# A change to a kernel

A Trainium2 kernel in raw Bass. Each change is traced through the code before it is run; then its result is given, and at the end why.

## The inputs

From the reference program:

~~~python
D_MODEL = 2048
BATCH = 1
SEQ = 256
DEPTH = 1
HEAD_DIM = 64
N_MIX_HEADS = D_MODEL // HEAD_DIM
A_HEADS = 3 * N_MIX_HEADS // 8
B_GROUPS = N_MIX_HEADS // 4
C_HEADS = N_MIX_HEADS - A_HEADS - B_GROUPS
A_WIDTH = A_HEADS * HEAD_DIM
B_WIDTH = B_GROUPS * HEAD_DIM
C_WIDTH = C_HEADS * HEAD_DIM
D_MIX = A_WIDTH + B_WIDTH + C_WIDTH
DILATED_PATTERNS = ((128, 1), (512, 4), (2048, 16))
BLOCK = 128
REL_BUCKETS = 32
REL_MAX_DISTANCE = 2048
CHUNK = 128
W_LORA = 64
A_LORA = 64
G_LORA = 256
C_LORA = W_LORA + A_LORA + G_LORA
C_IN_COLS = 3 * C_WIDTH + C_LORA
RWKV_GN_EPS = 64e-5
MEM_TOKENS = 256
MEM_HEADS = 4
MEM_HEAD_DIM = 128
MEM_INNER = MEM_HEADS * MEM_HEAD_DIM
D_FF = 5632
CONV_WIDTH = 3
IN_COLS = 3 * A_WIDTH + 2 * B_WIDTH + C_IN_COLS
NORM_EPS = 1e-6
NEG_INF = -1e30
DEPTH_2 = 2
GRID_W = 64
CTX_LEN = 256
D_MIX_2 = D_MODEL
D_CONV = D_MIX_2 // 4
D_ATTN = D_MIX_2 // 2
D_POOL = D_MIX_2 // 4
N_HEADS = 8
V_DIM = D_ATTN // N_HEADS
QK_DIM = V_DIM // 2
def setup_inputs(seed=0):
    out = dict(first_inputs(seed))
    for name, value in second_inputs(seed + 1).items():
        if name != "x":
            out[name + "_2"] = value
    return out
def setup_inputs(seed=0):
    import zlib
    import numpy as np
    out = dict(_drawn_inputs(seed))
    spreads = {}
    factors = {'rwkv_a0': 2.91,
     'rwkv_k_k': 38.327,
     'rwkv_ln_bias': 8.0,
     'ffn_conv_b': 6.769,
     'ctx_2': 4.477,
     'c_ctx_2': 2.921,
     'lam_q1_2': 8.0,
     'lam_k1_2': 8.0,
     'lam_q2_2': 64.0,
     'lam_k2_2': 64.0,
     'subln_g_2': 57.28,
     'pool_scale_2': 46.123}
    for name, (base, spread) in spreads.items():
        noise = np.random.default_rng([zlib.crc32(name.encode()), seed]).standard_normal(out[name].shape)
        drawn = base * np.exp(spread * noise) if base else spread * noise
        out[name] = jnp.asarray(drawn.astype(out[name].dtype))
    for name, factor in factors.items():
        out[name] = (out[name] * factor).astype(out[name].dtype)
    return out
~~~

## The kernel

This version passes the check below. Parts that the changes do not touch are left out, as marked.

~~~python
import math
from contextlib import ExitStack
import numpy as np
import concourse.bass as bass
from concourse import mybir
F32 = mybir.dt.float32
ACT = mybir.ActivationFunctionType
ALU = mybir.AluOpType
AX = mybir.AxisListType
P = 128
T = 256
D = 2048
KC = D // P
# ... lines 14 to 17 left out
FT = FF // P
HALF = FT // 2
MEM_HEADS = 4
HEADS2 = 8
SLOTS = 4
SLOT = HALF * P
RMS1_EPS, GN_EPS, RMS2_EPS, LN2_EPS = 1e-6, 64e-5, 1e-5, 1e-5
# ... lines 25 to 30 left out
TILE0, SLAB0 = {}, {}
_t = _s = 0
for _name, _nt, _ns in STAGES:
    TILE0[_name], SLAB0[_name] = _t, _s
# ... lines 35 to 89 left out
def build(nc, d):
    with ExitStack() as ctx:
# ... lines 92 to 94 left out
        arena = ctx.enter_context(nc.sbuf_tensor("arena", [P, SIZE], F32))
        bk = [ctx.enter_context(nc.psum_tensor(f"bank{i}", [P, 512], F32)) for i in range(8)]
        class Area:
            def __init__(self, start, size):
                self.start, self.at, self.end = start, start, start + size
            def take(self, n):
                self.at += n
                assert self.at <= self.end, (self.at, self.end)
                return arena[:, self.at - n:self.at]
        def tiles(ap, n=T):
            return ap.rearrange("p (t n) -> p t n", n=n)
        whole = Area(0, SIZE)
        ring = whole.take(SLOTS * SLOT)
        x_all, h_all, y_all = whole.take(2 * KC * T), whole.take(2 * KC * T), whole.take(2 * KC * T)
        Z_AT = whole.at
        z_all = whole.take(48 * T)
        slot = [ring[:, i * SLOT:(i + 1) * SLOT] for i in range(SLOTS)]
        X, H, Y = ([tiles(a[:, s * KC * T:(s + 1) * KC * T]) for s in range(2)] for a in (x_all, h_all, y_all))
        H2 = h_all.rearrange("p (s t n) -> p t s n", s=2, n=T)
# ... lines 114 to 119 left out
        def vec(name):
            o, n = VOFF[name]
            return vecs[:, o:o + n]
        MOD = whole.take(96 * 2).rearrange("p (t s) -> p t s", s=2)
        lam = whole.take(16)
# ... lines 125 to 127 left out
        w_in_slot = [sem(f"w_in_slot{i}") for i in range(SLOTS)]
        gemm_done, gemm_free = sem("gemm_done"), sem("gemm_free")
# ... lines 130 to 132 left out
        h_ready, y_ready, x_ready = sem("h_ready"), sem("y_ready"), sem("x_ready")
        named = {}
        def S(name):
            if name not in named:
                named[name] = sem(name)
            return named[name]
        class Chain:
# ... lines 140 to 145 left out
            def loop(self, i, per):
                self.base, self.i, self.per, self.n = self.base + self.n, i, per, 0
            def end(self, times):
                assert self.n == self.per, f"{self.n} steps in the loop's body, {self.per} said"
                self.base, self.i, self.n = self.base + self.per * times, None, 0
# ... lines 151 to 161 left out
        def at(view, i):
            if isinstance(i, int):
                return view[:, i, :]
            return view[:, bass.ds(i, 1), :].rearrange("p a n -> p (a n)")
# ... lines 166 to 210 left out
        cv = [f1.take(T) for _ in range(4)]
        gl = [f1.take(T) for _ in range(2)]
        c_rows = h_all[:, KC * T:].rearrange("p (s k) -> p s k", s=2)
        mod_w = [y_all[:, KC * T + n * D:KC * T + (n + 1) * D] for n in range(2)]
        mod_junk = x_all[:, KC * T:KC * T + D]
        macc = f1.take(8)
# ... lines 217 to 227 stand in the diff
        d_p = [hh.take(512) for _ in range(4)]
# ... lines 229 to 238 stand in the diff
            for dst, src in ((kbase, d["k_base"]), (vecs, d["vecs"]), (x_all[:, 0:KC * T], d["xT"])):
                sp.dma_start(dst, src).then_inc(loaded, 16)
            WEIGHTS = {"in1": "w_in", "out1": "w_out", "kv": "w_kv", "q": "w_q", "wo": "w_o",
                       "up": "w_up", "down": "w_down", "in20": "w_in2", "out20": "w_out2", "in21": "w_in2",
# ... lines 243 to 247 left out
            for name, nt, ns in STAGES:
                src, s0, t0 = d[WEIGHTS[name]], SLAB0[name], TILE0[name]
                off = ns if name in ("in21", "out21") else 0
                size = src.shape[2]
                def load(k, at):
                    sp.dma_start(slot[(s0 + k) % SLOTS][:, 0:size],
                                 src[at, :, :].rearrange("a p n -> p (a n)") if not isinstance(at, int) else src[at, :, :]
                                 ).then_inc(w_in_slot[(s0 + k) % SLOTS], 16)
                def one(k):
                    if s0 + k >= SLOTS:
                        sp.wait_ge(gemm_done, used[s0 + k - SLOTS])
# ... lines 259 to 262 left out
                if full >= 2:
                    with sp.Fori(0, full) as i:
                        for j in range(SLOTS):
                            sp.wait_ge(gemm_done, i * (SLOTS * nt // ns if nt != 47 else SLOTS) + used[s0 + j])
# ... lines 267 to 272 left out
            sp.dma_start(d["out"], x_all[:, 0:KC * T]).then_inc(S("stored"), 16)
            sp.wait_ge(S("stored"), 16)
        @block.gpsimd
        def _(pool):
            def load(dst, src, name):
                pool.dma_start(dst, src).then_inc(S(name), 16)
# ... lines 279 to 294 left out
            pool.wait_ge(gemm_done, TILE0["kv"] + TILES["kv"])
# ... lines 296 to 299 left out
            with pool.Fori(0, 47) as i:
                for n in range(2):
                    pool.wait_ge(S("mod_used"), i * 2 + (n + 1))
                    pool.dma_start(mod_w[n], d["w_mod"][bass.ds(i * 2 + (n + 2), 1), :, :].rearrange("a p n -> p (a n)")
                                   ).then_inc(S(f"mod_slot{n}"), 16)
            pool.wait_ge(S("mod_used"), 96)
# ... lines 306 to 315 stand in the diff
            sums, all_sums = [0], [0]
            def colsum(buf, n, width, after=None):
                if all_sums[0]:
                    pe.wait_ge(S("sum_read"), all_sums[0])
                all_sums[0] += 1
                if after:
                    pe.wait_ge(gemm_free, TILE0[after] + TILES[after])
# ... lines 323 to 328 left out
            def gemm(name, rhs, width, chunks=KC, first=0, n=None):
                n = TILES[name] if n is None else n
                t0, s0 = TILE0[name] + first, SLAB0[name] + first
                def tile(j, i):
                    s = s0 + j
                    pe.wait_ge(w_in_slot[s % SLOTS], (i + (s // SLOTS + 1)) * 16)
                    if not (isinstance(i, int) and t0 + 4 * i + j < 2):
                        pe.wait_ge(gemm_free, i * 4 + (t0 + j - 1))
                    w = slot[s % SLOTS]
                    for k in range(chunks):
                        last = mm(bk[(t0 + j) % 2][:, 0:width], w[:, k * P:(k + 1) * P], rhs(k),
                                  start=(k == 0), stop=(k == chunks - 1))
                    last.then_inc(gemm_done, 1)
                if t0 < 2:
                    for j in range(4):
                        tile(j, 0)
                    t0, s0, n = t0 + 4, s0 + 4, n - 4
                turns(pe, n, tile)
# ... lines 347 to 351 left out
            mm(bk[3][:, 0:4], ones, lam[:, 0:4], start=True, stop=True).then_inc(S("lam_mm"), 1)
            colsum(H[0], KC, T)
            pe.wait_ge(h_ready, 1)
# ... lines 355 to 390 left out
            for g in range(8):
                ct, o = g // 2, 64 * (g % 2)
# ... lines 393 to 397 left out
            with pe.Fori(0, C_TILES) as i:
# ... lines 399 to 490 left out
                mm(bk[5][:, 0:T], head_ones, bonus, start=True, stop=True).then_inc(S("rw_yi"), 1)
                pe.wait_ge(S("gn"), i * 2 + 1)
                mm(bk[2][:, 0:T], head_ones, yy, start=True, stop=True).then_inc(S("gn_sum"), 1)
                pe.wait_ge(S("gn"), i * 2 + 2)
                mm(bk[3][:, 0:T], head_ones, tmp, start=True, stop=True).then_inc(S("gn_sum"), 1)
# ... lines 496 to 498 left out
            pe.wait_ge(y_ready, 1)
            gemm("out1", lambda k: Y[0][:, k, :], T)
            pe.wait_ge(h_ready, 2)
# ... lines 502 to 504 left out
            pe.wait_ge(h_ready, 3)
# ... lines 506 to 525 left out
            for n in range(16):
                s = SLAB0["wo"] + n // 4
                pe.wait_ge(w_in_slot[s % SLOTS], 16 * (s // SLOTS + 1))
                pe.wait_ge(gemm_free, TILE0["wo"] + n - 1)
# ... lines 530 to 532 left out
                last.then_inc(gemm_done, 1)
            colsum(H[0], KC, T, "wo")
            colsum(H[0], KC, T)
            pe.wait_ge(h_ready, 4)
            gemm("up", lambda k: H[0][:, k, :], T)
            pe.wait_ge(S("f_act"), FT + 1)
            def down(j, i):
                s = SLAB0["down"] + 2 * j
                pe.wait_ge(gemm_free, i * 2 + (TILE0["down"] + j - 1))
                for half in range(2):
                    pe.wait_ge(w_in_slot[(s + half) % SLOTS], (i + ((s + half) // SLOTS + 1)) * 16)
                    for k in range(HALF):
                        last = mm(bk[(TILE0["down"] + j) % 2][:, 0:T], slot[(s + half) % SLOTS][:, k * P:(k + 1) * P],
                                  Z[:, half * HALF + k, :], start=(half == 0 and k == 0), stop=(half == 1 and k == HALF - 1))
# ... lines 547 to 602 stand in the diff
                w = 512 if layer == 0 else T
                src = X2 if layer == 0 else X[0]
                colsum(src, KC, w)
                colsum(H2 if layer == 0 else H[0], KC, w)
        @block.scalar
        def _(act):
# ... lines 609 to 614 left out
            def root(w=T):
                std()
                f(stat[:, 0:w], stat[:, 0:w], ACT.Sqrt).then_inc(std_ready, 1)
            def evac(name, dst, func=ACT.Copy, width=T, first=0, n=None, squares=None, view=None):
                n = TILES[name] if n is None else n
                t0 = TILE0[name] + first
                def tile(j, i):
                    act.wait_ge(gemm_done, i * 4 + (t0 + j + 1))
                    b = bk[(t0 + j) % 2][:, 0:width]
                    if view:
                        b = b.rearrange("p (s n) -> p s n", n=view)
                    last = f(dst(i * 4 + j), b, func)
                    if squares is not None:
                        last = f(at(squares, i * 4 + j), b, ACT.Square)
                    last.then_inc(gemm_free, 1)
                turns(act, n, tile)
            act.wait_ge(loaded, 48)
            f(h_all[:, 0:KC * T], x_all[:, 0:KC * T], ACT.Square).then_inc(sq_ready, 1)
            act.wait_ge(S("lam_mm"), 1)
            f(lam[:, 4:8], bk[3][:, 0:4], ACT.Exp).then_inc(S("lam_exp"), 1)
            root()
            evac("in1", lambda t: at(Z, t))
            act.wait_ge(gemm_free, TILE0["in1"] + 47)
            act.sem_inc(S("a_out"), 1)
            with act.Fori(0, A_TILES) as i:
                act.copy(at_v, at(Z, i + 2 * A_TILES)).then_inc(S("a_v"), 1)
                act.wait_ge(S("a_vt"), i + 1)
                act.copy(at_vt, bk[4][:, 0:T].rearrange("p (t n) -> p t n", n=P)).then_inc(S("a_vtok"), 1)
# ... lines 643 to 648 left out
                for hd in range(2):
                    act.wait_ge(S("a_pt"), i * 2 + (hd + 1))
                    act.copy(at_pt[hd], bk[5 + hd][:, 0:384]).then_inc(S("a_ptok"), 1)
                act.wait_ge(S("a_o"), i + 1)
                act.copy(at(Y[0], i), bk[7][:, 0:T]).then_inc(S("a_out"), 1)
# ... lines 654 to 702 left out
            f(h_all[:, 0:KC * T], x_all[:, 0:KC * T], ACT.Square).then_inc(sq_ready, 1)
            root()
            evac("q", lambda t: at(Z, t + 24))
            act.wait_ge(gemm_free, TILE0["q"] + 4)
            act.sem_inc(S("c_out"), 1)
            with act.Fori(0, MEM_HEADS) as i:
                act.wait_ge(S("c_out"), i + 1)
                act.copy(c_q, at(Z, i + 24))
                act.copy(c_v, at(Z, i + 20)).then_inc(S("c_stage"), 1)
                act.wait_ge(S("c_vt"), i + 1)
                act.copy(c_vt, bk[3][:, 0:T].rearrange("p (t n) -> p t n", n=P)).then_inc(S("c_vtok"), 1)
                act.wait_ge(S("c_max"), i + 1)
                for t in range(2):
                    last = f(c_p[:, t, :], bk[2][:, t * T:(t + 1) * T], ACT.Exp, scale=P ** -0.5,
                             bias=c_nm[:, t:t + 1], accum_out=c_den[:, t:t + 1])
                last.then_inc(S("c_exp"), 1)
                act.wait_ge(S("c_pt"), i + 1)
                act.copy(c_pt.rearrange("p t n -> p (t n)"), bk[4][:, :]).then_inc(S("c_ptok"), 1)
                act.wait_ge(S("c_o"), i + 1)
                act.copy(at(Y[0], i), bk[5][:, 0:T]).then_inc(S("c_out"), 1)
            for n in range(16):
                act.wait_ge(gemm_done, TILE0["wo"] + n + 1)
                b = bk[(TILE0["wo"] + n) % 2][:, 0:T]
                act.copy(Z[:, n, :], b)
                f(H[0][:, n, :], b, ACT.Square).then_inc(gemm_free, 1)
            root()
            act.wait_ge(x_ready, 2)
            f(h_all[:, 0:KC * T], x_all[:, 0:KC * T], ACT.Square).then_inc(sq_ready, 1)
            root()
            act.wait_ge(S("c_loaded"), 32)
            f(h_all[:, KC * T:], h_all[:, KC * T:], ACT.Silu).then_inc(S("c_silu"), 1)
            convf = vec("convf").rearrange("p (t w) -> p t w", w=4)
            def up(j, i):
                if j == 0:
                    act.wait_ge(S("f_act"), i * 2 + 1)
                act.wait_ge(gemm_done, i * 4 + (TILE0["up"] + j + 1))
# ... lines 739 to 741 left out
                if j % 2:
                    act.wait_ge(gemm_free, i * 4 + (TILE0["up"] + j))
# ... lines 744 to 747 left out
            for layer in range(2):
                name, w = f"in2{layer}", 512 // (layer + 1)
                ns = 2 - layer
                def z_to(o, width):
                    return lambda t: at(Z5[:, :, 0:width], t + o)
                def y_to(o):
                    if ns == 2:
                        return lambda t: (Y2[:, t + o] if isinstance(t, int) else
# ... lines 756 to 801 stand in the diff
                for s in range(ns):
                    last = f(h_all[:, s * KC * T:(s + 1) * KC * T], x_all[:, s * KC * T:(s + 1) * KC * T], ACT.Square)
                last.then_inc(sq_ready, 1)
                root(w)
        @block.vector
        def _(dve):
# ... lines 808 to 810 left out
            def stt(out, in0, scalar, in1, op0=ALU.mult, op1=ALU.mult):
                return v.scalar_tensor_tensor(out, in0, scalar, in1, op0, op1)
            def tt(out, in0, in1, op=ALU.mult):
                return v.tensor_tensor(out, in0, in1, op)
            def ts(out, in0, s1, s2=None, op0=ALU.mult, op1=ALU.add):
                if s2 is None:
                    return v.tensor_scalar(out, in0, s1, None, op0)
                return v.tensor_scalar(out, in0, s1, s2, op0, op1)
            def wait_sum():
                counts["sum"] += 1
                dve.wait_ge(sum_ready, counts["sum"])
            def rstd(n, eps, w=T):
                wait_sum()
                ts(stat[:, 0:w], bk[7][:, 0:w], 1.0 / n, eps).then_inc(var_ready, 1)
                counts["std"] += 1
                dve.wait_ge(std_ready, counts["std"])
# ... lines 827 to 833 stand in the diff
                return last
            def add_norm(src, gain):
                rstd(D, RMS1_EPS)
                step(normed(src, src, gain, KC))
                step(tt(X[0].rearrange("p t n -> p (t n)"), X[0].rearrange("p t n -> p (t n)"),
                        src.rearrange("p t n -> p (t n)"), ALU.add))
                dve.sem_inc(x_ready, 1)
# ... lines 841 to 843 left out
            tt(lam[:, 0:4], vec("lamq"), vec("lamk")).then_inc(S("lam_prod"), 1)
# ... lines 845 to 855 left out
            normed(H[0], X[0], gains(0), KC).then_inc(h_ready, 1)
# ... lines 857 to 863 left out
            dve.sem_inc(S("sgu_masked"), 1)
            dve.wait_ge(S("G_loaded"), 16)
            dve.wait_ge(gemm_free, TILE0["in1"] + 47)
            with dve.Fori(0, A_TILES) as i:
# ... lines 868 to 880 left out
                for hd in range(2):
# ... lines 882 to 885 left out
                    ts(at_s[hd][:, T:T + P], at_s[hd][:, T:T + P], den[:, 0:1]).then_inc(S("a_p"), 1)
# ... lines 887 to 1034 left out
            with dve.Fori(0, MEM_HEADS) as i:
# ... lines 1036 to 1038 left out
                ts(c_nm, c_nm, P ** -0.5).then_inc(S("c_max"), 1)
# ... lines 1040 to 1047 left out
            normed(H[0], X[0], gains(4), KC).then_inc(h_ready, 1)
            convf = vec("convf").rearrange("p (t w) -> p t w", w=4)
            def modulation(j, i):
                dve.wait_ge(S(f"mod_slot{j % 2}"), i * 32 + (16 * (j // 2) + 16))
                for c in range(2):
                    done = S("mod_used" if c else "mod_half")
                    v.scalar_tensor_tensor(mod_junk, mod_w[j % 2], 1.0, c_rows[:, c, :], ALU.mult, ALU.mult,
                                           accum_out=macc[:, 2 * j + c:2 * j + c + 1]).then_inc(done, 1)
# ... lines 1056 to 1060 left out
            def up(j, i):
                dve.wait_ge(S("f_part"), i * 4 + (j + 1))
                par, b = at(convf, i * 4 + j), bk[(TILE0["up"] + j) % 2]
                stt(cv[j][:, 1:T], b[:, 0:T - 1], par[:, 1:2], cv[j][:, 1:T], op1=ALU.add).then_inc(S("f_tap"), 1)
                dve.wait_ge(S("f_tap"), i * 4 + (j + 1))
                stt(cv[j][:, 2:T], b[:, 0:T - 2], par[:, 0:1], cv[j][:, 2:T], op1=ALU.add).then_inc(gemm_free, 1)
                if j % 2:
                    dve.wait_ge(gemm_free, i * 4 + (TILE0["up"] + j + 1))
# ... lines 1069 to 1071 left out
            dve.sem_inc(S("f_act"), 1)
# ... lines 1073 to 1080 left out
            dve.wait_ge(S("ctx_loaded"), 16)
# ... lines 1082 to 1086 left out
            step(modulate(0, 1))
            add_norm(Y[0], gains(5))
            step(modulate(0, 0))
            dve.sem_inc(h_ready, 1)
# ... lines 1091 to 1166 stand in the diff
                for g in range(4):
                    u = pool_u[:, g, 0:ns, :]
                    step(v.tensor_copy(pd[0][:, 0:ns, 8:8 + T], u))
                    a, b = pd
                    for m in range(g + 1):
                        lo, hi = (1, 0) if m == 0 else (2 ** (m - 1), 2 ** (m - 1))
                        e = (1, 2, 4, 8)[m]
# ... lines 1174 to 1180 stand in the diff
                        dve.wait_ge(S("p_mm"), n + 1)
                        step(stt(Y[s][:, 12 + g, :], bk[2][:, 0:T], vec("pscale")[:, 4 * layer + g:4 * layer + g + 1],
                                 Y[s][:, 12 + g, :]))
                    if g < 3:
# ... lines 1185 to 1190 stand in the diff
                        z = Z5[:, t, s * T:(s + 1) * T]
                        gate = MOD[:, layer * 48 + 32 + t:layer * 48 + 33 + t, s]
                        step(ts(z, z, gate))
                        last = stt(X[s][:, t, :], X[s][:, t, :], ALPHA, z, op1=ALU.add)
                    step(last)
                dve.sem_inc(sq_ready, 1)
                wait_sum()
                mean = bk[7][:, 0:w].rearrange("p (s n) -> p s n", n=T)
# ... lines 1199 to 1201 left out
                dve.sem_inc(S("sum_read"), 1)
                dve.sem_inc(S("centred"), 1)
# ... lines 1204 to 1210 left out
                if layer == 0:
                    for s in range(2):
                        step(modulate(1, s))
                    dve.sem_inc(h_ready, 1)
            dve.sem_inc(S("result"), 1)
def tiled(w, chunks):
    k, n = w.shape
# ... lines 1218 to 1223 stand in the diff
    a = {k: np.asarray(v) for k, v in a.items()}
    f = np.float32
    zeros = np.zeros
    lam = lambda x, y: np.concatenate([np.concatenate([a[x], a[y]]).T, zeros((64, 4), f)])
    rw = np.stack([cols(p.reshape(-1)) for p in (
# ... lines 1229 to 1231 left out
    order = np.arange(88).reshape(2, 44).T.reshape(-1)
# ... lines 1233 to 1242 left out
    up = tiled(a["ffn_w_up"][0], KC)[order]
    down = tiled(a["ffn_w_down"][0], FT)
# ... lines 1245 to 1248 left out
    arrays = {
        "vecs": np.concatenate([vecs[n] for n, _ in VECS], 1),
        "xT": act(a["x"][0]), "memT": act(a["mem"][0]), "ctxT": act(a["ctx_2"][0]),
        "w_mod": a["w_mod_2"].transpose(0, 2, 1).reshape(96, P, D),
        "c_rows": np.stack([a["c_2"][0], a["c_ctx_2"]]),
# ... lines 1254 to 1260 stand in the diff
        "pool_w": a["pool_w_2"].transpose(0, 2, 1, 3).reshape(2, P, 4 * P),
        **shape_constants(),
    }
    nc = bacc.Bacc("TRN2", target_bir_lowering=False, num_devices=1)
    d = {}
    for name in arrays:
        arrays[name] = np.ascontiguousarray(arrays[name])
        d[name] = nc.dram_tensor(f"in_{name}", arrays[name].shape, F32, kind="ExternalInput").ap()
# ... lines 1269 to 1274 stand in the diff
    y = r.results[0]["out_x"]
    return y.reshape(P, KC, T).transpose(2, 1, 0).reshape(1, T, D)
~~~

## The check

Each version is built for the chip and then run in the instruction-level simulator with its race detector on. The run must end, and the outputs must be finite and agree with the reference within bounds. A version can fail by a data race, a semaphore race, a deadlock, NaN or inf, wrong values, a read of memory that it has not written, or a refusal by the build. The simulator fills memory that was never written with NaN and refuses most reads of bytes that still belong to an earlier tile.

## Change 1, to the kernel above

~~~diff
--- before.py
+++ after.py
@@ -217,11 +217,12 @@
         b2 = Area(SCR.start, SCR.end - SCR.start)
         pool_u = b2.take(4 * 512).rearrange("p (t s n) -> p t s n", s=2, n=T)
         krope = b2.take(2 * T + P)
+        conv_tap = b2.take(3)
         rope_cos, rope_sin, rope_perm = krope[:, 0:T], krope[:, T:2 * T], krope[:, 2 * T:2 * T + P]
         Z5 = tiles(z_all, 512)
-        hh = Area(SLOTS * SLOT + 2 * KC * T, 2 * KC * T)
-        kpool = tiles(hh.take(4 * T))
-        poolw = tiles(hh.take(4 * P), P)
+        hh = Area(SLOTS * SLOT, 2 * KC * T)
+        kpool = [slot[g][:, KC * P:KC * P + T] for g in range(4)]
+        poolw = [slot[g][:, KC * P + T:KC * P + T + P] for g in range(4)]
         d_q = [hh.take(T) for _ in range(2)]
         d_k, d_v, d_vt = hh.take(512), hh.take(512), tiles(hh.take(512), P)
         D_P_AT = hh.at
@@ -229,10 +230,12 @@
         d_at = tiles(hh.take(1024))
         d_sq, d_t1, d_t2 = hh.take(T), hh.take(T), hh.take(T)
         d_nm, d_den = hh.take(4), hh.take(4)
+        conv_in = tiles(hh.take(4 * 512), 512)
         PADN = T + 16
         pp = Area(D_P_AT, 2048)
         pd = [pp.take(2 * PADN).rearrange("p (s n) -> p s n", s=2) for _ in range(2)]
         pool_d = pp.take(512)
+        CALLS = [[(0, 0, 4, 4, 24), (1, 1, 2, 4, 40)], [(2, 0, 4, 8, 24)]]
         block = ctx.enter_context(nc.Block())
         @block.sync
         def _(sp):
@@ -306,10 +309,21 @@
             load(x_all[:, KC * T:], d["ctxT"], "ctx_loaded")
             pool.wait_ge(S("f_act"), FT + 1)
             load(krope, d["k_rope"], "rope_loaded")
+            pool.wait_ge(gemm_done, TILE0["down"] + 16)
+            for g in range(4):
+                load(kpool[g], d["k_pool"][:, g * T:(g + 1) * T], "pool_loaded")
+                load(poolw[g], d["pool_w"][0, :, g * P:(g + 1) * P], "pool_loaded")
             for layer in range(2):
-                pool.wait_ge(gemm_done, TILE0[f"in2{layer}"] + 56)
-                load(kpool, d["k_pool"].rearrange("p (g n) -> p g n", n=T), "pool_loaded")
-                load(poolw, d["pool_w"][layer].rearrange("p (g n) -> p g n", n=P), "pool_loaded")
+                w = (2 - layer) * KC * T
+                pool.wait_ge(h_ready, 5 + layer)
+                pool.wait_ge(S("ctx_loaded"), 16)
+                pool.dma_start(d["x_save"][:, 0:w], x_all[:, 0:w]).then_inc(S("x_saved"), 16)
+                pool.wait_ge(S("x_saved"), 16 * (layer + 1))
+                pool.wait_ge(y_ready, 2 + layer)
+                load(x_all[:, 0:w], d["x_save"][:, 0:w], "x_back")
+                if layer == 0:
+                    for g in range(4):
+                        load(poolw[g], d["pool_w"][1, :, g * P:(g + 1) * P], "pool_loaded")
         @block.tensor
         def _(pe):
             mm = nc.tensor.matmul
@@ -547,56 +561,80 @@
                 last.then_inc(gemm_done, 1)
             turns(pe, 16, down, unit=2)
             colsum(H[0], KC, T, "down")
-            def diff_attention(call, s):
-                keys = 4 if s == 0 else 2
-                with pe.Fori(0, HEADS2) as i:
+            def two_heads(i, name, layer, call, s, keys, beside, first):
+                width = 512 // (layer + 1)
+                rhs = (lambda k: H2[:, k]) if layer == 0 else (lambda k: H[0][:, k, :])
+                def projection():
+                    for j in range(beside):
+                        t, sl = TILE0[name] + first + j, SLAB0[name] + first + j
+                        pe.wait_ge(w_in_slot[sl % SLOTS], (i * (beside // SLOTS) + (sl // SLOTS + 1)) * 16)
+                        pe.wait_ge(gemm_free, i * beside + (t - 1))
+                        for k in range(KC):
+                            last = mm(bk[t % 2][:, 0:width], slot[sl % SLOTS][:, k * P:(k + 1) * P], rhs(k),
+                                      start=(k == 0), stop=(k == KC - 1))
+                            if k == KC - 1:
+                                last.then_inc(gemm_done, 1)
+                            if k % 4 == 3:
+                                yield
+                quarters = projection()
+                def beside_it(n):
+                    for _ in range(n * beside // 4):
+                        next(quarters)
+                for hd in range(2):
+                    n = i * 2 + (call * HEADS2 + hd + 1)
+                    pe.wait_ge(S("d_stage"), n)
                     if s == 0:
-                        pe.wait_ge(S("d_stage"), i + (call * HEADS2 + 1))
-                        mm(bk[2][:, 0:T], rope_perm, Z5[:, bass.ds(i, 1), 0:T].rearrange("p a n -> p (a n)"), start=True, stop=True)
-                        mm(bk[2][:, T:2 * T], rope_perm, Z5[:, bass.ds(i + 8, 1), 0:T].rearrange("p a n -> p (a n)"),
-                           start=True, stop=True).then_inc(S("d_rot"), 1)
-                    pe.wait_ge(S("d_stage"), i + (call * HEADS2 + 1))
+                        for half, z in ((0, 0), (T, 8)):
+                            last = mm(bk[2][:, half:half + T], rope_perm,
+                                      Z5[:, bass.ds(i * 2 + (hd + z), 1), 0:T].rearrange("p a n -> p (a n)"),
+                                      start=True, stop=True)
+                        last.then_inc(S("d_rot"), 1)
                     for t in range(keys):
                         last = nc.tensor.transpose(bk[3][:, t * P:(t + 1) * P], d_v[:, t * P:(t + 1) * P], ident)
                     last.then_inc(S("d_vt"), 1)
-                    pe.wait_ge(S("d_q"), i + (call * HEADS2 + 1))
+                    beside_it(2)
+                    pe.wait_ge(S("d_q"), n)
                     for comp in range(2):
                         for qt in range(2):
                             last = mm(bk[4 + 2 * comp + qt][:, 0:keys * P], d_q[comp][:, qt * P:(qt + 1) * P],
                                       d_k[:, 0:keys * P], start=True, stop=True)
                     last.then_inc(S("d_s"), 1)
-                    pe.wait_ge(S("d_a"), i + (call * HEADS2 + 1))
-                    pe.wait_ge(S("d_vtok"), i + (call * HEADS2 + 1))
+                    beside_it(3)
+                    pe.wait_ge(S("d_a"), n)
+                    pe.wait_ge(S("d_vtok"), n)
                     for kt in range(keys):
                         for qt in range(2):
                             last = nc.tensor.transpose(bk[2 + kt // 2][:, (kt % 2) * T + qt * P:(kt % 2) * T + (qt + 1) * P],
                                                        d_p[qt][:, kt * P:(kt + 1) * P], ident)
                     last.then_inc(S("d_at"), 1)
-                    pe.wait_ge(S("d_attok"), i + (call * HEADS2 + 1))
+                    beside_it(1)
+                    pe.wait_ge(S("d_attok"), n)
                     for kt in range(keys):
                         last = mm(bk[6][:, 0:T], d_vt[:, kt, :], d_at[:, kt, :], start=(kt == 0), stop=(kt == keys - 1))
                     last.then_inc(S("d_o"), 1)
-                    pe.wait_ge(S("d_osq"), i + (call * HEADS2 + 1))
+                    beside_it(1)
+                    pe.wait_ge(S("d_osq"), n)
                     mm(bk[7][:, 0:T], ones, d_sq, start=True, stop=True).then_inc(S("d_ss"), 1)
+                    beside_it(1)
+                assert next(quarters, None) is None
             for layer in range(2):
                 name = f"in2{layer}"
                 pe.wait_ge(h_ready, 5 + layer)
                 if layer == 0:
-                    gemm(name, lambda k: H2[:, k], 512)
+                    gemm(name, lambda k: H2[:, k], 512, n=24)
                 else:
-                    gemm(name, lambda k: H[0][:, k, :], T, n=24)
-                    gemm(name, lambda k: H2[:, k], 512, first=24, n=16)
-                    gemm(name, lambda k: H[0][:, k, :], T, first=40, n=16)
+                    gemm(name, lambda k: H[0][:, k, :], T, n=8)
+                    gemm(name, lambda k: H2[:, k], 512, first=8, n=16)
                 pe.wait_ge(S("rope_loaded"), 16)
-                diff_attention(2 * layer, 0)
-                if layer == 0:
-                    diff_attention(1, 1)
-                pe.wait_ge(S("pool_loaded"), 32 * (layer + 1))
+                for call in CALLS[layer]:
+                    with pe.Fori(0, HEADS2 // 2) as i:
+                        two_heads(i, name, layer, *call)
+                pe.wait_ge(S("pool_loaded"), 128 + 64 * layer)
                 for g in range(4):
                     for s in range(2 - layer):
                         n = g * (2 - layer) + s + 8 * layer
                         pe.wait_ge(S("p_diff"), n + 1)
-                        mm(bk[2][:, 0:T], poolw[:, g, :], pool_d[:, s * T:(s + 1) * T], start=True, stop=True
+                        mm(bk[2][:, 0:T], poolw[g], pool_d[:, s * T:(s + 1) * T], start=True, stop=True
                            ).then_inc(S("p_mm"), 1)
                 pe.wait_ge(y_ready, 2 + layer)
                 gemm(f"out2{layer}", (lambda k: Y2[:, k]) if layer == 0 else (lambda k: Y[0][:, k, :]), 512 if layer == 0 else T)
@@ -756,46 +794,61 @@
                                           Y2[:, bass.ds(t + o, 1)].rearrange("p a s n -> p (a s) n"))
                     return lambda t: at(Y[0], t + o)
                 vw = T if ns == 2 else None
-                evac(name, z_to(0, w), width=w, n=12)
-                evac(name, z_to(12, w), ACT.Silu, width=w, first=12, n=4)
-                act.wait_ge(S("conv_done"), layer + 1)
-                evac(name, z_to(0, w), width=w, first=16, n=8)
-                evac(name, z_to(8, 512), width=512, first=24, n=16)
-                evac(name, y_to(4), ACT.Silu, width=w, first=40, n=8, view=vw)
-                if layer == 0:
-                    evac(name, lambda t: pool_u[:, t], width=w, first=48, n=4, view=T)
-                else:
-                    evac(name, lambda t: pool_u[:, t, 0, :], width=w, first=48, n=4)
-                evac(name, y_to(12), ACT.Silu, width=w, first=52, n=4, view=vw)
-                act.wait_ge(gemm_free, TILE0[name] + 56)
-                act.wait_ge(gemm_done, TILE0[name] + 56)
-                for call, s in (((0, 0), (1, 1)) if layer == 0 else ((2, 0),)):
-                    keys = 4 if s == 0 else 2
-                    with act.Fori(0, HEADS2) as i:
-                        o = call * HEADS2
-                        act.wait_ge(S("d_y"), i + (o + 1))
-                        if s == 0:
-                            act.copy(d_v, at(Z5, i + 16))
-                            act.copy(d_k[:, T:512], at(Z5[:, :, T:512], i + 8)).then_inc(S("d_stage"), 1)
-                        else:
-                            act.copy(d_v[:, 0:T], at(Z5[:, :, T:512], i + 16))
-                            act.copy(d_k[:, 0:T], at(Z5[:, :, T:512], i + 8)).then_inc(S("d_stage"), 1)
-                        act.wait_ge(S("d_vt"), i + (o + 1))
-                        act.copy(d_vt[:, 0:keys], bk[3][:, 0:keys * P].rearrange("p (t n) -> p t n", n=P)
-                                 ).then_inc(S("d_vtok"), 1)
-                        act.wait_ge(S("d_max"), i + (o + 1))
-                        for n in range(4):
-                            last = f(d_p[n][:, 0:keys * P], bk[4 + n][:, 0:keys * P], ACT.Exp, scale=0.125,
-                                     bias=d_nm[:, n:n + 1], accum_out=d_den[:, n:n + 1])
-                        last.then_inc(S("d_exp"), 1)
-                        act.wait_ge(S("d_at"), i + (o + 1))
-                        for b in range(keys // 2):
-                            last = act.copy(d_at[:, 2 * b:2 * b + 2].rearrange("p t n -> p (t n)"), bk[2 + b][:, :])
-                        last.then_inc(S("d_attok"), 1)
-                        act.wait_ge(S("d_o"), i + (o + 1))
-                        f(d_sq, bk[6][:, 0:T], ACT.Square).then_inc(S("d_osq"), 1)
-                        act.wait_ge(S("d_var"), i + (o + 1))
-                        f(d_t1, d_t1, ACT.Sqrt).then_inc(S("d_std"), 1)
+                evac(name, z_to(0, w), width=w, n=8)
+                evac(name, z_to(8, 512), width=512, first=8, n=16)
+                act.wait_ge(gemm_free, TILE0[name] + 24)
+                act.wait_ge(S("x_saved"), 16 * (layer + 1))
+                def beside(i, j, per, first):
+                    t = TILE0[name] + first + j
+                    act.wait_ge(gemm_done, i * per + (t + 1))
+                    b = bk[t % 2][:, 0:w]
+                    if per == 4 and first == 40:
+                        j += 4
+                    if j < 2:
+                        f(y_to(4)(i * 2 + j), b.rearrange("p (s n) -> p s n", n=T) if vw else b, ACT.Silu).then_inc(gemm_free, 1)
+                    elif j == 2:
+                        dst = pool_u.rearrange("p t s n -> p t (s n)")[:, :, 0:w]
+                        act.copy(at(dst, i), b).then_inc(gemm_free, 1)
+                    elif j == 3:
+                        f(y_to(12)(i), b.rearrange("p (s n) -> p s n", n=T) if vw else b, ACT.Silu).then_inc(gemm_free, 1)
+                    else:
+                        if j == 4:
+                            act.wait_ge(S("conv_done"), i + (4 * layer + 1))
+                        f(conv_in[:, j - 4, 0:w], b, ACT.Silu if j == 7 else ACT.Copy).then_inc(gemm_free, 1)
+                for call, s, keys, per, first in CALLS[layer]:
+                    with act.Fori(0, HEADS2 // 2) as i:
+                        for hd in range(2):
+                            n = i * 2 + (call * HEADS2 + hd + 1)
+                            t0 = hd * per // 2
+                            act.wait_ge(S("d_y"), n)
+                            if s == 0:
+                                act.copy(d_v, at(Z5, i * 2 + (16 + hd)))
+                                act.copy(d_k[:, T:512], at(Z5[:, :, T:512], i * 2 + (8 + hd))).then_inc(S("d_stage"), 1)
+                            else:
+                                act.copy(d_v[:, 0:T], at(Z5[:, :, T:512], i * 2 + (16 + hd)))
+                                act.copy(d_k[:, 0:T], at(Z5[:, :, T:512], i * 2 + (8 + hd))).then_inc(S("d_stage"), 1)
+                            act.wait_ge(S("d_vt"), n)
+                            act.copy(d_vt[:, 0:keys], bk[3][:, 0:keys * P].rearrange("p (t n) -> p t n", n=P)
+                                     ).then_inc(S("d_vtok"), 1)
+                            if per == 8:
+                                beside(i, t0, per, first)
+                            act.wait_ge(S("d_max"), n)
+                            for m in range(4):
+                                last = f(d_p[m][:, 0:keys * P], bk[4 + m][:, 0:keys * P], ACT.Exp, scale=0.125,
+                                         bias=d_nm[:, m:m + 1], accum_out=d_den[:, m:m + 1])
+                            last.then_inc(S("d_exp"), 1)
+                            beside(i, t0 + (1 if per == 8 else 0), per, first)
+                            act.wait_ge(S("d_at"), n)
+                            for b in range(keys // 2):
+                                last = act.copy(d_at[:, 2 * b:2 * b + 2].rearrange("p t n -> p (t n)"), bk[2 + b][:, :])
+                            last.then_inc(S("d_attok"), 1)
+                            if per == 8:
+                                beside(i, t0 + 2, per, first)
+                            act.wait_ge(S("d_o"), n)
+                            f(d_sq, bk[6][:, 0:T], ACT.Square).then_inc(S("d_osq"), 1)
+                            act.wait_ge(S("d_var"), n)
+                            f(d_t1, d_t1, ACT.Sqrt).then_inc(S("d_std"), 1)
+                            beside(i, t0 + per // 2 - 1, per, first)
                 name = f"out2{layer}"
                 evac(name, z_to(0, w), width=w)
                 act.wait_ge(S("centred"), layer + 1)
@@ -827,7 +880,8 @@
                 dve.sem_inc(S("sum_read"), 1)
                 step(v.reciprocal(stat[:, 0:w], stat[:, 0:w]))
             def spread(ap, times):
-                return ap.rearrange("p (a n) -> p a n", a=1).to_broadcast([P, times, ap.shape[1]])
+                one = ap.rearrange("p (a n) -> p a n", a=1)
+                return one.to_broadcast([P, times, ap.shape[1]]) if times > 1 else one
             def normed(dst, src, gain, n):
                 for k in range(n):
                     last = stt(dst[:, k, :], src[:, k, :], gain[:, k:k + 1], stat[:, 0:T])
@@ -1091,76 +1145,83 @@
             for layer in range(2):
                 ns, w = 2 - layer, 512 // (layer + 1)
                 name = f"in2{layer}"
-                dve.wait_ge(gemm_free, TILE0[name] + 16)
-                u, bb, c, g = (Z5[:, 4 * n:4 * n + 4, 0:w] for n in range(4))
-                conv2 = vec("conv2")[:, 12 * layer:12 * layer + 12]
-                step(tt(c, c, u))
-                for ct in range(4):
-                    last = ts(u[:, ct], c[:, ct], conv2[:, 4 + ct:5 + ct])
-                step(last)
-                for ct in range(4):
-                    us, vs = (a[:, ct].rearrange("p (s n) -> p s n", n=T) for a in (u, c))
-                    step(stt(us[:, :, 1:T], vs[:, :, 0:T - 1], conv2[:, ct:ct + 1], us[:, :, 1:T], op1=ALU.add))
-                    step(stt(us[:, :, 0:T - 1], vs[:, :, 1:T], conv2[:, 8 + ct:9 + ct], us[:, :, 0:T - 1], op1=ALU.add))
-                step(tt(bb, bb, g))
-                for s in range(ns):
-                    last = tt(Y[s][:, 0:4], u[:, :, s * T:(s + 1) * T], bb[:, :, s * T:(s + 1) * T])
-                last.then_inc(S("conv_done"), 1)
-                dve.wait_ge(gemm_free, TILE0[name] + 56)
-                dve.wait_ge(gemm_done, TILE0[name] + 56)
+                conv2 = vec("conv2")[:, 12 * layer:12 * layer + 12].rearrange("p (k c) -> p c k", c=4)
+                def convolve(i):
+                    u, c, b, g = (conv_in[:, m, 0:w] for m in range(4))
+                    tap = conv_tap
+                    step(v.tensor_copy(tap, at(conv2, i)))
+                    step(tt(c, c, u))
+                    step(ts(u, c, tap[:, 1:2]))
+                    us, cs_ = (a.rearrange("p (s n) -> p s n", n=T) for a in (u, c))
+                    step(stt(us[:, :, 1:T], cs_[:, :, 0:T - 1], tap[:, 0:1], us[:, :, 1:T], op1=ALU.add))
+                    step(stt(us[:, :, 0:T - 1], cs_[:, :, 1:T], tap[:, 2:3], us[:, :, 0:T - 1], op1=ALU.add))
+                    step(tt(b, b, g))
+                    for s in range(ns):
+                        last = tt(at(Y[s], i), u[:, s * T:(s + 1) * T], b[:, s * T:(s + 1) * T])
+                    last.then_inc(S("conv_done"), 1)
+                dve.wait_ge(gemm_free, TILE0[name] + 24)
+                dve.wait_ge(S("x_saved"), 16 * (layer + 1))
                 for hd in range(2):
                     last = v.memset(d_q[hd], 0.0)
                 step(last)
                 dve.wait_ge(S("rope_loaded"), 16)
                 if layer == 0:
                     dve.sem_inc(S("d_y"), 1)
-                for call, s in (((0, 0), (1, 1)) if layer == 0 else ((2, 0),)):
-                    keys = 4 if s == 0 else 2
-                    o = call * HEADS2
-                    with dve.Fori(0, HEADS2) as i:
-                        step.loop(i, 12 if s == 0 else 7)
-                        if s == 0:
-                            ro = 0 if call == 0 else HEADS2
-                            q, k = at(Z5[:, :, 0:T], i), at(Z5[:, :, 0:T], i + 8)
-                            dve.wait_ge(S("d_rot"), i + (ro + 1))
-                            tt(d_t1, q, rope_cos)
-                            step(tt(d_t2, bk[2][:, 0:T], rope_sin))
-                            step(tt(d_t1, d_t1, d_t2, ALU.add))
-                            v.tensor_copy(d_q[0][0:64, :], d_t1[0:64, :])
-                            step(v.tensor_copy(d_q[1][64:P, :], d_t1[64:P, :]))
-                            tt(d_t1, k, rope_cos)
-                            step(tt(d_t2, bk[2][:, T:2 * T], rope_sin))
-                            step(tt(d_k[:, 0:T], d_t1, d_t2, ALU.add))
-                            dve.sem_inc(S("d_q"), 1)
-                        else:
-                            q = at(Z5[:, :, T:2 * T], i)
-                            v.tensor_copy(d_q[0][0:64, :], q[0:64, :])
-                            v.tensor_copy(d_q[1][64:P, :], q[64:P, :]).then_inc(S("d_q"), 1)
-                        dve.wait_ge(S("d_s"), i + (o + 1))
-                        for n in range(4):
-                            last = v.reduce_max(d_nm[:, n:n + 1], bk[4 + n][:, 0:keys * P], AX.X, negate=True)
-                        step(last)
-                        ts(d_nm, d_nm, 0.125).then_inc(S("d_max"), 1)
-                        dve.wait_ge(S("d_exp"), i + (o + 1))
-                        step(v.reciprocal(d_den, d_den))
-                        step(ts(d_den[:, 2:4], d_den[:, 2:4], lam[:, 10 + layer:11 + layer]))
-                        for qt in range(2):
-                            last = ts(d_p[qt][:, 0:keys * P], d_p[qt][:, 0:keys * P], d_den[:, qt:qt + 1])
-                        step(last)
-                        for qt in range(2):
-                            last = stt(d_p[qt][:, 0:keys * P], d_p[2 + qt][:, 0:keys * P], d_den[:, 2 + qt:3 + qt],
-                                       d_p[qt][:, 0:keys * P], op1=ALU.add)
-                        last.then_inc(S("d_a"), 1)
-                        dve.wait_ge(S("d_ss"), i + (o + 1))
-                        ts(d_t1, bk[7][:, 0:T], 1.0 / P, RMS2_EPS).then_inc(S("d_var"), 1)
-                        dve.wait_ge(S("d_std"), i + (o + 1))
-                        step(v.reciprocal(d_t1, d_t1))
-                        step(tt(d_t1, bk[6][:, 0:T], d_t1))
-                        y = at(Y[s], i + 4)
-                        step(stt(y, d_t1, vec("subln")[:, layer:layer + 1], y))
-                        dve.sem_inc(S("d_y"), 1)
-                    step.end(HEADS2)
-                dve.wait_ge(S("pool_loaded"), 32 * (layer + 1))
+                    dve.sem_inc(S("conv_done"), 1)
+                for call, s, keys, per, first in CALLS[layer]:
+                    with dve.Fori(0, HEADS2 // 2) as i:
+                        step.loop(i, 24 + (6 if per == 8 else 0) if s == 0 else 14 + 6)
+                        for hd in range(2):
+                            n = i * 2 + (call * HEADS2 + hd + 1)
+                            if s == 0:
+                                rot = i * 2 + ((0 if call == 0 else HEADS2) + hd + 1)
+                                q, k = at(Z5[:, :, 0:T], i * 2 + hd), at(Z5[:, :, 0:T], i * 2 + (8 + hd))
+                                dve.wait_ge(S("d_rot"), rot)
+                                tt(d_t1, q, rope_cos)
+                                step(tt(d_t2, bk[2][:, 0:T], rope_sin))
+                                step(tt(d_t1, d_t1, d_t2, ALU.add))
+                                v.tensor_copy(d_q[0][0:64, :], d_t1[0:64, :])
+                                step(v.tensor_copy(d_q[1][64:P, :], d_t1[64:P, :]))
+                                tt(d_t1, k, rope_cos)
+                                step(tt(d_t2, bk[2][:, T:2 * T], rope_sin))
+                                step(tt(d_k[:, 0:T], d_t1, d_t2, ALU.add))
+                                dve.sem_inc(S("d_q"), 1)
+                            else:
+                                q = at(Z5[:, :, T:2 * T], i * 2 + hd)
+                                v.tensor_copy(d_q[0][0:64, :], q[0:64, :])
+                                v.tensor_copy(d_q[1][64:P, :], q[64:P, :]).then_inc(S("d_q"), 1)
+                            dve.wait_ge(S("d_s"), n)
+                            for m in range(4):
+                                last = v.reduce_max(d_nm[:, m:m + 1], bk[4 + m][:, 0:keys * P], AX.X, negate=True)
+                            step(last)
+                            ts(d_nm, d_nm, 0.125).then_inc(S("d_max"), 1)
+                            dve.wait_ge(S("d_exp"), n)
+                            step(v.reciprocal(d_den, d_den))
+                            step(ts(d_den[:, 2:4], d_den[:, 2:4], lam[:, 10 + layer:11 + layer]))
+                            for qt in range(2):
+                                last = ts(d_p[qt][:, 0:keys * P], d_p[qt][:, 0:keys * P], d_den[:, qt:qt + 1])
+                            step(last)
+                            for qt in range(2):
+                                last = stt(d_p[qt][:, 0:keys * P], d_p[2 + qt][:, 0:keys * P], d_den[:, 2 + qt:3 + qt],
+                                           d_p[qt][:, 0:keys * P], op1=ALU.add)
+                            last.then_inc(S("d_a"), 1)
+                            dve.wait_ge(S("d_ss"), n)
+                            ts(d_t1, bk[7][:, 0:T], 1.0 / P, RMS2_EPS).then_inc(S("d_var"), 1)
+                            dve.wait_ge(S("d_std"), n)
+                            step(v.reciprocal(d_t1, d_t1))
+                            step(tt(d_t1, bk[6][:, 0:T], d_t1))
+                            if s == 0:
+                                dve.wait_ge(gemm_free, i * per + (TILE0[name] + first + hd + 1))
+                            y = at(Y[s], i * 2 + (4 + hd))
+                            step(stt(y, d_t1, vec("subln")[:, layer:layer + 1], y))
+                            dve.sem_inc(S("d_y"), 1)
+                        if per == 8 or s == 1:
+                            dve.wait_ge(gemm_free, i * per + (TILE0[name] + first + per))
+                            convolve(i)
+                    step.end(HEADS2 // 2)
+                dve.wait_ge(S("conv_done"), 4 * (layer + 1) + 1)
+                dve.wait_ge(gemm_free, TILE0[name] + 56)
+                dve.wait_ge(S("pool_loaded"), 128 + 64 * layer)
                 for a in pd:
                     last = v.memset(a[:, 0:ns], 0.0)
                 step(last)
@@ -1174,7 +1235,7 @@
                         step(tt(b[:, 0:ns, e:PADN - e], a[:, 0:ns, e - lo:PADN - e - lo], a[:, 0:ns, e + hi:PADN - e + hi], ALU.add))
                         a, b = b, a
                     mean = a[:, 0:ns, 8:8 + T]
-                    step(tt(mean, mean, kpool[:, g:g + 1, :].to_broadcast([P, ns, T])))
+                    step(tt(mean, mean, spread(kpool[g], ns)))
                     for s in range(ns):
                         n = g * ns + s + 8 * layer
                         tt(pool_d[:, s * T:(s + 1) * T], mean[:, s], u[:, s], ALU.subtract).then_inc(S("p_diff"), 1)
@@ -1185,6 +1246,7 @@
                         v.memset(pd[0][:, 0:ns, 0:8], 0.0)
                         step(v.memset(pd[0][:, 0:ns, 8 + T:], 0.0))
                 dve.sem_inc(y_ready, 1)
+                dve.wait_ge(S("x_back"), 16 * (layer + 1))
                 for t in range(KC):
                     dve.wait_ge(gemm_free, TILE0[f"out2{layer}"] + t + 1)
                     for s in range(ns):
@@ -1218,6 +1280,11 @@
     return np.ascontiguousarray(w.reshape(chunks, P, n // P, P).transpose(2, 1, 0, 3).reshape(n // P, P, chunks * P))
 def cols(v):
     return v.reshape(-1, P).T
+def in2_order():
+    qkv = list(range(16, 40))
+    gates = [[40 + 2 * p, 41 + 2 * p, 48 + p, 52 + p] for p in range(4)]
+    conv = [[p, 8 + p, 4 + p, 12 + p] for p in range(4)]
+    return [qkv + sum(gates, []) + sum(conv, []), qkv + sum((g + c for g, c in zip(gates, conv)), [])]
 def kernel(**a):
     import concourse.bacc as bacc
     from concourse.bass_utils import run_bass_kernel_spmd as run
@@ -1254,7 +1321,7 @@
         "w_in": tiled(a["w_in"][0], KC), "w_out": tiled(a["w_out"][0], KC), "w_kv": tiled(a["mem_wkv"][0], KC),
         "w_q": tiled(a["mem_wq"][0], KC), "w_o": o.reshape(4, 4, P, 512).transpose(0, 2, 1, 3).reshape(4, P, 2048),
         "w_up": up, "w_down": down.reshape(16, P, 2, SLOT).transpose(0, 2, 1, 3).reshape(32, P, SLOT),
-        "w_in2": np.concatenate([tiled(w, KC) for w in a["w_in_2"]]),
+        "w_in2": np.concatenate([tiled(w, KC)[o] for w, o in zip(a["w_in_2"], in2_order())]),
         "w_out2": np.concatenate([tiled(w, KC) for w in a["w_out_2"]]),
         "ups": np.concatenate([wa, gup], 2).reshape(P, C_TILES * 3 * P),
         "sgu_w": a["sgu_w"][0].transpose(2, 0, 1).reshape(P, 8 * P), "sgu_b": a["sgu_b"][0],
@@ -1269,6 +1336,7 @@
     d["sgu_w"] = d["sgu_w"].rearrange("p (g n) -> p g n", n=P)
     d["ups"] = d["ups"].rearrange("p (g n) -> p g n", n=3 * P)
     d["skew"] = nc.dram_tensor("skew", (A_HEADS * P * 384,), F32, kind="Internal").ap()
+    d["x_save"] = nc.dram_tensor("x_save", (P, 2 * KC * T), F32, kind="Internal").ap()
     d["out"] = nc.dram_tensor("out_x", (P, KC * T), F32, kind="ExternalOutput").ap()
     build(nc, d)
     r = run(nc, [{f"in_{n}": v for n, v in arrays.items()}], core_ids=[0])
~~~

### Trace

1. The hunks, in order.
 - Layout: `conv_tap` added to b2. The `hh` area moves from H's second half base (`SLOTS*SLOT + 2*KC*T`) to `SLOTS*SLOT`, the start of `x_all`. `kpool`/`poolw` move into slot tails at column KC*P. `conv_in` and `CALLS` are new.
 - gpsimd: per-slot pool loads; X saved to DRAM `x_save` and loaded back.
 - tensor: `two_heads` interleaves projection with attention; gemm is cut to 24 tiles.
 - scalar: `beside` evacuations. `spread` with times 1.
 - vector: `convolve`, new waits, `x_back`.
 - host: `in2_order`, `x_save`.

2. Area size. Whole order is ring, then x_all, h_all, y_all, these three 2*KC*T = 8192 columns each. The old hh start, SLOTS*SLOT + 8192, is h_all; the new one is x_all. Takes: d_q 512, d_k/d_v/d_vt 1536, d_p 2048, d_at 1024, d_sq/t1/t2 768, d_nm/d_den 8, conv_in 2048: 7944 of 8192. pp = 2048 from D_P_AT: pd 2*2*272 = 1088, pool_d 512, total 1600. It fits.
 H must now stay live through attention, since projections read it; X is scratch, hence the save.

3. Slot tails. SLOT = HALF*P, FF 5632 gives FT 44, HALF 22, SLOT 2816. KC*P = 2048; kpool 2048..2303, poolw 2304..2431, inside 2816. Does a later weight load overwrite the tail? Loads write `[:, 0:size]`, size = src.shape[2]: 2048 for in2/out2. Down slabs use 2816, and the pool waits `gemm_done >= TILE0["down"] + 16`, after every down matmul. Any down slab has landed by then. Closed.

4. Save and scratch. Pool waits h_ready 5 (layer 0). The vector engine increments h_ready after `step(modulate(0, 0))`; X stops changing there, as add_norm(Y[0]) is earlier. The unseen lines include x_all second half, ctx_loaded, waited by Pool. Save increments x_saved by 16; waits 16*(layer+1).
 Layer 1: h_ready 6 follows modulate(1, s) after layer 0's norm, with X final. w = 4096 columns saved, but hh scratch extends to 7944: columns 4096.. are X[1], no longer needed in layer 1. The final output reads X[0] only.

5. First scratch writers after the save: ACT's d_v copy follows `act.wait_ge(S("x_saved"), ...)`; DVE's d_q memset follows its own. PE reads d_v after d_stage. Between h_ready 5 and the save, does anyone write x_all? evac in2 writes Z5. `f(h_all, x_all, Square)` reads only. In layer 1 colsum(src) reads are before h_ready 6 by way of the stats. Closed.

6. Restore. Pool waits y_ready 2+layer, then loads x_all. y_ready comes after DVE's pool loop, whose last p_mm was waited, so PE's pool_d reads are done. ACT's d_* accesses precede d_y; DVE waits conv_done 4*(layer+1)+1 itself. ACT's last Square of d_sq and Sqrt are followed by DVE's d_std wait. ACT's conv_in writes are covered by gemm_free +56 and DVE's convolve step. DVE writes X after `x_back` 16*(layer+1). `load` increments by 16. Is the DRAM write of x_save complete? Pool waits x_saved before. Layer 1's save over layer 0's restore read: Pool waits h_ready 6, after DVE waited x_back. Ordered.

7. Pool weights for layer 1: after y_ready 2, all PE pool matmuls are done (DVE waited p_mm). pool_loaded counts: 8 loads * 16 = 128, then +4*16 = 192 = 128+64. The 128 wait requires all eight. DVE's kpool is not reloaded. Closed.
 `d["pool_w"][0, :, g*P...]` is legal as a [P,128] slice; d["k_pool"] was 2D before, as its rearrange shows.

8. Tile order. Old in20: 0-3,4-7,8-11,12-15 conv; 16-23 q, 24-39 k,v; 40-47 gate, 48-51 pool u, 52-55 pool gate. in2_order: qkv 16..39, 24 tiles; layer 0: gates 16, conv 16; layer 1: interleaved 8s. List order [gates+conv, mixed]. Old conv: z 0-3 u, 4-7 bb, 8-11 c, 12-15 silu g. conv list [p, 8+p, 4+p, 12+p] gives conv_in u, c, b, g; convolve unpacks u, c, b, g and g is Silu at j=7. Match.
 Gates: 40+2p, 41+2p to Y 4+2i+j; 48+p u; 52+p to Y 12+p. Match.
 Layer 0 call 0: per 4, first 24: pairs 0..3 are gates 24..39. Call 1: first 40, per 4, j+=4. Layer 1: per 8, first 24..55. Match.

9. gemm with n=24, layer 0: turns over 24. Layer 1: n=8 and then first=8, n=16: q width T, kv width 512. Old kv layer 1 read H2 (both streams) likewise. SLAB0 with SLOTS 4: the sync engine still loads all 56 slabs, waiting on gemm_done in `used`; `projection` increments gemm_done per tile. w_in_slot wait: i*(beside//4) + sl//4+1, times 16: beside 4 gives +1 per trip, 8 gives +2. Correct: sl%4 is constant as beside is a multiple of 4.

10. PE gemm_free wait i*beside + (t-1): tile t needs tile t-2 freed, that is count t-1. Bank t%2, parity stable. Banks 0,1 only, while attention uses 2..7. Trip boundary between calls is sequential.

11. Does beside_it deplete correctly? beside=4: yields at k=3,7,11,15, 16 yields; per head 2+3+1+1+1 = 8 `next`s, two heads 16. The last yield follows then_inc; then `next(quarters, None)` returns None. For 8: n*2, 32. Good.
 Order deadlock check, per 4, head 0: tiles 0,1 matter: quarters 2 (before d_q), 5 after d_s (tile 0 complete at 4), 6 after d_at, 7 after d_o, 8 after d_osq+ss: tile 1 complete. ACT: beside(t0=0) after d_exp: PE issued tile 0 in the 3 after d_s, with no wait on ACT but gemm_free of earlier tiles. Good. Then beside(t0+1) after d_std: tile 1 completes after d_ss. PE's next wait for it: head 1 tile 2 needs tile 0 free, done. Tile 3 needs tile 1 free: done at the end of head 0. Good.
 Per 8: head 0 takes 4,10,12,14,16 quarters: tile 0 after d_vt, tile 1 mid after d_s (quarter 8), tile 2 at 12 after d_at, tile 3 at 16. ACT: beside t0 after d_vtok, then t0+1 after d_exp, t0+2 after d_attok, t0+3 at end. PE at quarters 9-10 begins tile 2, needing tile 0 freed: ACT does that before d_max. Tile 3 begins at quarter 13, after d_attok wait plus d_o: needs tile 1 freed, done after d_exp. Next head's tile 4 needs tile 2 freed: done. No cycle.

12. DVE gate waits. s==0: `gemm_free >= i*per + TILE0+first+hd+1`; hd 0: tile 0; hd 1: tile 1 (Y gate 4+2i+1). For per 8, j=1 is in head 0. For per 4 head 0 reads Y 4+2i (j=0), freed after d_exp. Good. Call 1 writes Y[1] gates: evacuated in call 0. Closed by queue order and earlier waits on DVE: trip 3's wait was first+3*4+2 = 38, and the Y[1] gate at 4..11 was written by tile 37 at most. Good.
 Does DVE's convolve, at per 8, wait first+per: ACT evacuates tile 7 after d_std of head 1, which DVE gave. conv_done then: ACT j==4 waits `i + 4*layer + 1`: initial sem_inc at layer 0 gives 1, each convolve +1; layer 1 i=0 needs 5 = 1+4. Good. In per 8, j=4 sits in head 1 before d_max of that head, and convolve(i-1) is earlier on DVE. No cycle.

13. gemm_free increments by ACT alone, in sequence, so no mixing. conv_done: sem_inc then DVE's tt increments, one engine; value 1's sem_inc might precede work but nothing reads before.
 d_y initial for layer 1: d_y waits n = i*2 + 16+hd+1; after 16 heads d_y is 17. Good.

14. step counts. s==0 per head: rope steps: tt, add, copy, tt, add = 5; reduce step 6, reciprocal 7, ts 8, p 9, reciprocal 10, tt 11, stt 12. Two heads 24. convolve: tap, c, u, stt, stt, b = 6. s==1: 7*2+6 = 20. Match.

15. conv2 view: "p (k c) -> p c k", c=4: [P,4,3]; old indices ct, 4+ct, 8+ct equal k*4+c. at(conv2,i) for a dynamic i yields bass.ds(...).rearrange to [P,3], stride 4. A strided ("p a n -> p (a n)") merge with a=1 resembles Z5[:, :, T:512] uses, which the kernel already has. conv_tap read before loop reuse: convolve's step orders it.
 Is conv_tap's storage shared? b2 shares SCR with f1 users; krope follows the f_act wait and conv_tap is written far later. b2 growth of 3 columns is checked by take against SCR.end; the total is in left-out lines.

16. Scratch writes on Y by ACT and DVE: does at(Y[s], i) with dynamic i in convolve clash with the previous layer's readers? Layer 1 writes Y[0] tiles 0-3 after out20's gemm, long since done. pool_u layer 1: layer-0 DVE pool loop is before y_ready. `Y2[:, t+o]` dynamic in y_to: called with i*2+j for the register form, handled.
 Layer 0 h_all: `f(h_all..., Square)` for the post-out2 sum overwrites H after gemm_done. ACT waits `centred`; fine. x_all Square reads X after x_back through DVE.

17. PSUM: DVE reads bk[7] at d_var and bk[6] after d_std. bk[2] at d_rot of head n+1 versus ACT's read of bk[2] in d_attok: PE waited d_attok. bk[3] transposes likewise. bk[6] of the next head's d_s versus DVE's read in tt(d_t1, bk[6]): PE waits d_q(n+1), incremented by DVE after. For s==1 too, d_q is on DVE after the reads. bk[7] in d_s: same. ACT's d_exp read of bk4..7 precedes d_a. Bank 7 d_ss after d_osq. Bank 2 pool matmul after p_diff. Good.
 d_t1: ACT Sqrt writes; d_k staging by ACT at T:512 after d_y(n). DVE d_k[:, 0:T] for s==0 is after d_rot, after d_stage; PE reads after d_q. In call 1, ACT writes d_k[:, 0:T] after d_y. PE reads d_k[0:256] after d_q(DVE), which in s==1 has no wait on d_stage, but PE waits d_stage itself.
 DVE s==1 writes d_q after the prior head's d_ss wait, so PE is done with it. Closed.

18. pd reuse: pd memset at D_P_AT over d_p and part of d_at? pp 2048 equals d_p exactly; last readers are PE transposes, ordered by d_ss.
 The `spread` shape for ns=1 stays [P,1,T] against mean [P,1,T].

19. Forecast: no fault found. The riskiest access is the overlay of attention scratch on x_all, closed by `act.wait_ge(S("x_saved"), 16 * (layer + 1))` and the `x_back` wait. Residual doubt lies in left-out lines (`turns`, `used`, b2's total).

Verdict before the run: it passes the check (chance of passing: 77 in 100).

### Result

The version passed the check.

## Why change 1 passed

A near version failed with a data race:

~~~text
RaceCondition: Single-core race (core 0)
READ(arena) without proper synchronization with prior op WRITE(arena) that updates ctx_loaded to 16, but this READ only waited on ctx_loaded >= 0. Both are SDMA packets (numbered per (queue, engine) ring, over the whole run, in the order their producers registered them): prior is packets on SWDGE queue 0 (qPoolDynamic) engines 0,1,2,3,4,5,6,7,8,9,10,11,12,13,14,15 (#113 on engine 0); current is packets on SWDGE queue 0 (qPoolDynamic) engines 0,1,2,3,4,5,6,7,8,9,10,11,12,13,14,15 (#123 on engine 0): same ring (engine 0), but no packet from #113 up to (not including) #123 carries DMB, and a bit  [cut]
[cut]
~~~

From that version to this one:

~~~diff
--- before.py
+++ after.py
@@ -316,5 +316,6 @@
             for layer in range(2):
                 w = (2 - layer) * KC * T
-                pool.wait_ge(h_ready, 4 + layer)
+                pool.wait_ge(h_ready, 5 + layer)
+                pool.wait_ge(S("ctx_loaded"), 16)
                 pool.dma_start(d["x_save"][:, 0:w], x_all[:, 0:w]).then_inc(S("x_saved"), 16)
                 pool.wait_ge(S("x_saved"), 16 * (layer + 1))
@@ -619,5 +620,5 @@
             for layer in range(2):
                 name = f"in2{layer}"
-                pe.wait_ge(h_ready, 4 + layer)
+                pe.wait_ge(h_ready, 5 + layer)
                 if layer == 0:
                     gemm(name, lambda k: H2[:, k], 512, n=24)
~~~

The near version broke where Pool copies `x_all` to `x_save`, since the scratch now overlays `x_all`. Pool itself issued `load(x_all[:, KC*T:], d["ctxT"], "ctx_loaded")` earlier, and the copy reads those bytes. The deciding rule, from the skill page on DMA, is that two DMAs on one queue are not ordered; where the second reads what the first wrote, the first one's completion semaphore must be waited on before the second is issued. The message says the same: the `arena` read "only waited on ctx_loaded >= 0", against packets on the same ring.

In the near version Pool waited for `h_ready` 4 + layer. Four is the value from `normed(H[0], X[0], gains(4), KC).then_inc(h_ready, 1)`, before `dve.wait_ge(S("ctx_loaded"), 16)`, so that wait did not cover the load. It also left the copy unordered with `add_norm(Y[0], gains(5))`, which the printed part of the message does not name.

Here `pool.wait_ge(h_ready, 5 + layer)` follows `step(modulate(0, 0))`, and `pool.wait_ge(S("ctx_loaded"), 16)` names the load directly. The PE wait moved to 5 as well. Either Pool edit alone is not run. The scratch is then guarded by the `x_saved` waits on the scalar and vector engines, and the restore by `dve.wait_ge(S("x_back"), 16 * (layer + 1))`.

On a chip. No chip run of this version is shown, and a pass in the simulator leaves that open.

The trace in hindsight. The forecast was right. Step 4 decided it, tying the save to `h_ready` 5 and `ctx_loaded`; steps 5 and 6 closed the overlay.

False: step 1, "H's second half base": `SLOTS*SLOT + 2*KC*T` is the start of `h_all`, by step 2's order. Step 1 also lists `spread` under scalar; it is defined and called in the vector engine's block. Step 4, "The unseen lines include x_all second half": that load is printed in the diff. Step 12, "d_std of head 1, which DVE gave": the scalar engine increments `d_std`; the vector engine gives `d_var`. Step 13, "gemm_free increments by ACT alone": the vector engine's `up` also increments it; within in2 only the scalar engine does.

Step 15's b2 total and step 19's `turns` and `used` rested on left-out lines; the pass settles them for this build and simulator.

To carry over. When scratch is laid over a live buffer that is first saved by DMA, check that the issuing queue waits, directly or through the signal of an engine that has waited, for the completion of every earlier DMA load into that buffer and for the semaphore count reached after its last compute write, not the count before it.
